# A change to a kernel

A Trainium2 kernel in raw Bass. Each change is traced through the code before it is run; then its result is given, and at the end why.

## The inputs

From the reference program:

~~~python
D_MODEL = 1024
BATCH = 1
SEQ = 256
DEPTH = 2
DEC_BATCH = 8
DEC_SEQ = 8
PAST_LEN = 2048
PAGE_SIZE = 128
BRANCH_WIDTH = D_MODEL // 2
N_BRANCH = 3
LRU_WIDTH = BRANCH_WIDTH
LRU_BLOCKS = 8
LRU_BLOCK = LRU_WIDTH // LRU_BLOCKS
CONV_WIDTH = 4
LRU_C = 8.0
MLA_HEADS = 8
QK_NOPE = 64
QK_ROPE = 32
QK_HEAD = QK_NOPE + QK_ROPE
V_HEAD = BRANCH_WIDTH // MLA_HEADS
Q_LORA = D_MODEL // 4
KV_LORA = D_MODEL // 4
ROPE_THETA = 10000.0
Q_BLOCK = 128
ATTN_SCALE = QK_HEAD ** -0.5
CHUNK = 128
SGU_WIDTH = BRANCH_WIDTH
SGU_GROUPS = 4
SGU_GROUP_DIM = SGU_WIDTH // SGU_GROUPS
D_FF = ((8 * D_MODEL + 3 * 256 - 1) // (3 * 256)) * 256
EPS = 1e-6
NEG_INF = -1e30
OFF_CQ = LRU_WIDTH
OFF_CKV = OFF_CQ + Q_LORA
OFF_KPE = OFF_CKV + KV_LORA
OFF_U = OFF_KPE + QK_ROPE
OFF_V = OFF_U + SGU_WIDTH
OFF_G = OFF_V + SGU_WIDTH
IN_WIDTH = OFF_G + N_BRANCH * D_MODEL
kernel_name = 'hybrid_rglru_mla_chunkmlp_decode_step'
~~~

## The kernel

This version passes the check below. Parts that the changes do not touch are left out, as marked.

~~~python
from contextlib import ExitStack
import numpy as np
import concourse.bass as bass
from concourse import mybir
DEPTH, D, SEQ, NB, NT = 2, 1024, 256, 8, 8
TS = NB * NT
T = SEQ + TS
KT = D // 128
H, DN, DR, DV = 8, 64, 32, 64
HT = H * NT
KVL = 256
PAGE, NPG, PAST, NPHYS = 128, 16, 2048, 160
# ... lines 13 to 21 left out
SCALE = float((DN + DR) ** -0.5)
GELU_C = float(np.sqrt(2.0 / np.pi)) * 0.044715
GELU_A = 1.0 / 0.044715
ROW = KVL + 2
# ... lines 26 to 28 left out
MASKED = -1e30
RROWS, RRAW, PHALF = 4, 8, 8
ROUND = 18
MERGE = (0, 2, 1)
PAIR_BANK = (4, 6, 7, 5)
def _columns(parts):
    at, n = {}, 0
    for name, width in parts:
        at[name] = (n, n + width)
# ... lines 38 to 45 left out
def build_program(nc, ins, outs):
    f32, f32r, i32 = mybir.dt.float32, mybir.dt.float32r, mybir.dt.int32
    ALU, ACT, AX = mybir.AluOpType, mybir.ActivationFunctionType, mybir.AxisListType
    ctx = ExitStack()
    def sb(name, shape, dt=f32, on=None):
        return (on or ctx).enter_context(nc.sbuf_tensor(name, shape, dt))
# ... lines 52 to 59 left out
    small = sb("small", [128, 48])
    hlast = sb("hlast", [128, 4, 1 + NB])
# ... lines 62 to 75 stand in the diff
    xpp = sb("xpp", [128, 4, 3 + SEQ], on=st1)
    xps = sb("xps", [128, 4, NB, 3 + NT], on=st1)
    xc = sb("xc", [128, 4, T], on=st1)
    tr = sb("tr", [128, 4, T], on=st1)
# ... lines 80 to 86 stand in the diff
    qabs = sb("qabs", [128, 2, NB, HT], on=st)
# ... lines 88 to 93 stand in the diff
    pst = sb("pst", [128, 3, 8], on=st2)
    beside_scores = sb("beside_scores", [128, 4 * T - 3 * 384 - 24], on=st2)
    kpe = sb("kpe", [128, T], on=st2)
# ... lines 97 to 99 left out
    qpe = sb("qpe", [128, 2, T], on=st2)
    st3 = ExitStack()
    tmp8 = sb("tmp8", [128, KT, T], on=st3)
# ... lines 103 to 106 left out
    ge = sb("ge", [128, 4, T], on=st3)
    wsp = sb("wsp", [128, 4, 128], on=st3)
    wss = sb("wss", [128, 4, TS], on=st3)
    sbias = sb("sbias", [128, 4, T], on=st3)
# ... lines 111 to 117 stand in the diff
    st3.close()
    st3 = ExitStack()
    under_keys = sb("under_keys", [128, 512], on=st3)
# ... lines 121 to 127 stand in the diff
    olatT = sb("olatT", [128, 2, H, TS], on=st4)
    olat = sb("olat", [128, KVL + 2], on=st4)
    m1 = sb("m1", [128, HT], on=st4)
    before_low = ExitStack()
    beside_low = sb("beside_low", [128, HT], on=before_low)
    snp = sb("snp", [128, HT], on=before_low)
    before_low.close()
    snp_hl = sb("snp_hl", [128, 2 * HT], f32r, on=st4)
# ... lines 136 to 153 left out
    prob = sb("prob", [128, NPG, HT], on=st4)
# ... lines 155 to 168 left out
    st5.close()
    PS = ctx.enter_context(nc.psum_tensor("PS", [128, 8, 512], f32))
# ... lines 171 to 183 stand in the diff
    class Signal:
        def __init__(self, name, per_layer, credit=0):
            self.sem = ctx.enter_context(nc.semaphore(name))
            self.per_layer, self.credit = per_layer, credit
        def at(self, l, n):
            return l * self.per_layer + (n + self.credit)
    x_moved = [Signal(f"x_moved{i}", 0) for i in range(2)]
    consts_in = Signal("tables_loaded", 0)
    consts_set = Signal("consts_set", 0)
    vec_in = Signal("vec_loaded", 16)
    small_in = Signal("small_weights_loaded", 16 * 4)
    attw_in = Signal("key_weights_loaded", 16 * 2)
    wv_in = Signal("value_weights_loaded", 16 * 2)
    raw_in = [Signal(f"weights_loaded{s}", 16 * UNITS // SLOTS) for s in range(SLOTS)]
    hi_done = Signal("weights_hi", UNITS)
    lo_done = Signal("weights_lo", UNITS)
    unit_done = Signal("unit_done", UNITS, credit=SLOTS)
# ... lines 201 to 211 left out
    z_scaled = Signal("projection_scaled", 17 + 24)
# ... lines 213 to 230 left out
    lru_h = Signal("lru_scanned", 1)
    y0h = Signal("y0_hi_ready", 1)
    y0_ready = Signal("y0_ready", 1)
    gsq = Signal("gelu_square", 2)
    garg = Signal("gelu_argument", 2)
    gth = Signal("gelu_tanh", 2)
# ... lines 237 to 240 left out
    var_mm = Signal("sgu_var_sum", 1)
    sgu_rs = Signal("sgu_rs", 1)
    sgu_scaled = Signal("sgu_scaled", 1)
    vln = Signal("sgu_v_ready", 1)
# ... lines 245 to 248 left out
    sgu_y = Signal("sgu_gated", 2)
    y2h = Signal("y2_hi_ready", 1)
# ... lines 251 to 253 left out
    qn_ready = Signal("query_scaled", 2)
# ... lines 255 to 257 left out
    qpz_ready = Signal("query_rotary_heads_and_mask_ready", 3)
# ... lines 259 to 265 left out
    vp_ready = Signal("value_ready", 2)
    abs_mm = Signal("absorbed_done", 1)
    abs_ready = Signal("absorbed_ready", 1)
    sel_mm = Signal("rotary_spread", 1)
    q128_ready = Signal("rotary_spread_ready", 1)
# ... lines 271 to 273 left out
    sn_copied = Signal("new_scores_copied", 1)
    sn_ready = Signal("new_scores_masked", 2)
# ... lines 276 to 281 stand in the diff
    ps_pv = Signal("prompt_pv", H)
# ... lines 283 to 304 left out
    s_exp = Signal("seq_exp", NB)
    pv_mm = Signal("page_values", NPG * NB)
    s_ev = Signal("seq_values_copied", NB)
    s_l = Signal("seq_sums", NB)
    s_o = Signal("seq_normalised", NB)
    s_oT = Signal("seq_transposed", NB)
    s_done = Signal("seq_done", NB)
# ... lines 312 to 320 left out
    ff_p = Signal("ffn_z_scaled_and_product", 2 * NF)
# ... lines 322 to 329 stand in the diff
        return q * (16 * NPG // 4) + 32 * (m // 4 + 1)
    def tpages_all(b, c):
        return b * (16 * CHUNK * NCH // TBUF) + 16 * CHUNK * (c // TBUF + 1)
    def nope(par):
        return sraw[:, par]
# ... lines 335 to 361 left out
    def _(sp):
# ... lines 363 to 397 left out
        def sequence(l, b):
            of = pages_at(b)
            for c in range(NCH):
                load_tpages(l, b, c, of)
                if c == 0:
                    if not (isinstance(b, int) and b < 3):
                        load_rows(l, b - 3, 7, pages_at(b - 3))
                    if not (isinstance(b, int) and b < 2):
                        older = pages_at(b - 2)
                elif not (isinstance(b, int) and b < 2):
                    load_rows(l, b - 2, c - 1, older)
        def weights(l, u):
            sp.wait_ge(lo_done.sem, l * UNITS + (u - SLOTS + 1))
            sp.dma_start(raw[:, u % SLOTS, :], ins["stream"][bass.ds(l * UNITS + u, 1)].rearrange(
                "o p n -> p (o n)")).then_inc(raw_in[u % SLOTS].sem, 16)
# ... lines 413 to 427 stand in the diff
            with sp.Fori(0, (NB - 4) // 2) as i:
# ... lines 429 to 472 left out
    def _(pool):
# ... lines 474 to 498 left out
        for l in range(DEPTH):
# ... lines 500 to 515 left out
            for j in range(4):
# ... lines 517 to 526 left out
                nc.gpsimd.tensor_tensor(xc[:, j, SEQ:T].rearrange("p (b t) -> p b t", b=NB), taps[0], taps[2], ALU.add).then_inc(conv_sample.sem, 1)
                pool.drain()
            pool.wait_ge(small_in.sem, small_in.at(l, 64))
            pool.sem_inc(waits_passed, 1)
            nc.gpsimd.affine_select(out=wsp[:], in_=wsp[:], compare_op=ALU.is_ge, fill=0.0, base=0,
                                    pattern=[[0, 4], [1, 128]], channel_multiplier=-1)
            nc.gpsimd.affine_select(out=wss[:], in_=wss[:], compare_op=ALU.is_ge, fill=0.0, base=128 - TS,
                                    pattern=[[0, 4], [1, TS]], channel_multiplier=-1).then_inc(sgu_w.sem, 1)
            nc.gpsimd.memset(qpz[:], 0.0)
            pool.wait_ge(attw_in.sem, attw_in.at(l, 32))
# ... lines 537 to 542 stand in the diff
            pool.dma_start(wv_first[:], ins["wv"][bass.ds(l, 1)].rearrange("o p a b -> p (o a) b")).then_inc(wv_in.sem, 16)
            pool.wait_ge(kpe_ready.sem, kpe_ready.at(l, 1))
            pool.sem_inc(waits_passed, 1)
            pool.wait_ge(cscaled.sem, cscaled.at(l, 2))
            pool.sem_inc(waits_passed, 1)
            pool.dma_start(outs["lat"][bass.ds(l, 1)].rearrange("o p k t -> p (o k) t"), lat[:]).then_inc(out_sent.sem, 16)
            pool.dma_start(outs["kpe"][bass.ds(l, 1)].rearrange("o p t -> p (o t)"), kpe[0:DR, :]).then_inc(out_sent.sem, 16)
            pool.wait_ge(uq_copied.sem, uq_copied.at(l, 6))
            pool.sem_inc(waits_passed, 1)
            nc.gpsimd.memset(qz[:], 0.0).then_inc(q_zeroed.sem, 1)
            pool.wait_ge(qpe_ready.sem, qpe_ready.at(l, 1))
            pool.sem_inc(waits_passed, 1)
            pool.drain()
            for r in range(2):
                rows = slice(32 * r, 32 * r + 32)
                nc.gpsimd.tensor_copy(qpz[rows].rearrange("p (j r) t -> p r j t", r=4)[:, r], qpe[rows])
            pool.drain().then_inc(qpz_ready.sem, 1)
            pool.wait_ge(abs_mm.sem, abs_mm.at(l, 1))
# ... lines 561 to 594 stand in the diff
                    src = qabs[:, k, bass.ds(b, 1), :].rearrange("p o (g c) -> p (o g) c", g=2)
                    nc.gpsimd.tensor_copy(comb_hi[:, k, :, q0:q0 + 32], src)
            def place_low(b, par):
                q0 = 0 if par else 288
                for k in range(2):
                    src = qabs[:, k, bass.ds(b, 1), :].rearrange("p o (g c) -> p (o g) c", g=2)
                    nc.gpsimd.tensor_tensor(comb_lo[:, k, :, q0:q0 + 32], src,
                                            f(comb_hi[:, k, :, q0:q0 + 32]), ALU.subtract)
# ... lines 603 to 606 left out
            def rope_high(b, par):
                each, hi_, _ = rope_parts(b, par)
                nc.gpsimd.tensor_tensor(hi_, each, quarter, ALU.mult)
            def rope_low(b, par):
                each, hi_, lo_ = rope_parts(b, par)
                nc.gpsimd.tensor_tensor(lo_, each, f(hi_), ALU.subtract)
# ... lines 613 to 625 stand in the diff
                at, g = slice(64 * (c % 2), 64 * (c % 2) + 64), c // 2 % 2
# ... lines 627 to 629 left out
            def split_probabilities(q, k):
                if k == 0:
                    pool.wait_ge(s_exp.sem, s_exp.at(l, q + 1))
                    pool.sem_inc(waits_passed, 1)
                if not (isinstance(q, int) and q == 0 and k < 2):
                    pool.wait_ge(pv_mm.sem, pv_mm.at(l, q * NPG + (4 * k - 4)))
                    pool.sem_inc(waits_passed, 1)
# ... lines 637 to 645 left out
            def rows_lo(q, m):
                pool.wait_ge(rows_hi.sem, rows_hi.at(l, q * (NPG // 2) + (m + 1)))
                pool.sem_inc(waits_passed, 1)
                at, src = slice(2 * (m % 2), 2 * (m % 2) + 2), slice(2 * (m % 4), 2 * (m % 4) + 2)
                nc.gpsimd.tensor_tensor(r_lo[:, at, :], rrow[:, src, :], f(r_hi[:, at, 0:KVL]), ALU.subtract).then_inc(rows_split.sem, 1)
            def sequence(b, par, values=True, last=False):
                for c in range(NCH):
                    if values and c and c % 2 == 0:
                        split_probabilities(b - 2, c // 2)
                    if c + 1 < NCH:
# ... lines 656 to 662 stand in the diff
                            nc.gpsimd.tensor_copy(r_hi[:, i, KVL:ROW], ones[:, 0:2])
                        pool.drain()
                        nc.gpsimd.memset(mx[HT:128], 0.0)
                        pool.drain().then_inc(p_free.sem, 1)
                    if values and c == 0:
                        new_lo(b - 2)
# ... lines 669 to 684 stand in the diff
            pool.wait_ge(ps_pv.sem, ps_pv.at(l, H))
            pool.sem_inc(waits_passed, 1)
# ... lines 687 to 709 left out
    def _(pe):
        mm = nc.tensor.matmul
# ... lines 712 to 715 left out
        def tiles(out, slot, pairs, first=True, last=True):
# ... lines 717 to 741 left out
        def project(l):
# ... lines 743 to 821 left out
            pe.wait_ge(qn_ready.sem, qn_ready.at(l, 1))
            for k, b in ((0, 4), (1, 5)):
                pe.wait_ge(bank_free[b].sem, banks.take(l, b))
                for j in range(4):
                    last = mm(PS[:, b, 128 * j:128 * j + 128], wkT[:, j, 128 * k:128 * k + 128],
                              qz[:, 2 * j:2 * j + 2, SEQ:T], start=True, stop=True)
# ... lines 828 to 834 stand in the diff
                last.then_inc(vp_mm.sem, 1)
# ... lines 836 to 842 left out
            pe.sem_inc(waits_passed, 1)
# ... lines 844 to 862 left out
        def spatial(l):
            pe.wait_ge(sgu_w.sem, sgu_w.at(l, 1))
            for g in range(4):
# ... lines 866 to 870 left out
                mm(PS[:, 4 + g, SEQ:T], v_tokens[:, 2, 128 * g:128 * g + 128], wss[:, g, :], start=True, stop=True).then_inc(sgu_mm.sem, 1)
        def prompt_attention(l):
# ... lines 873 to 892 stand in the diff
            v_transposed(l, 0, 4)
            v_transposed(l, 1, 5)
            v_transposed(l, 2, 7)
            pe.wait_ge(vp_ready.sem, vp_ready.at(l, 2))
            for h in range(H):
# ... lines 898 to 900 left out
                pe.wait_ge(ps_prob.sem, ps_prob.at(l, h + 1))
# ... lines 902 to 919 left out
        def keys(l, b, p, par):
# ... lines 921 to 935 left out
            c0 = 0 if par else 32
# ... lines 937 to 979 left out
        def sequence(l, b, par, tail=True, values=True, older=True):
# ... lines 981 to 1020 left out
        def pages_end_and_first_round(l):
# ... lines 1022 to 1055 left out
            seq_transpose(l, b, 4)
            pe.wait_ge(y0_ready.sem, y0_ready.at(l, 1))
            pe.wait_ge(y2_ready.sem, y2_ready.at(l, 1))
            branch(l, 0, 0)
            branch(l, 0, 1)
            pe.wait_ge(wv_in.sem, wv_in.at(l, 32))
            sample_values(l)
            for o in range(2, 8):
                branch(l, 0, o)
            pe.wait_ge(yvh.sem, yvh.at(l, 1))
            pe.wait_ge(y1_ready.sem, y1_ready.at(l, 1))
            pe.sem_inc(waits_passed, 1)
# ... lines 1068 to 1087 left out
        def ffn(l):
            def merged_product(m, ks):
                for k in ks:
                    if m == 0:
                        pe.wait_ge(mg.sem, mg.at(l, k + 1))
                    done = tiles(PS[:, m % 4, 0:T], (U_E + m) % SLOTS, [(k, mg_hi[:, k, :], mg_lo[:, k, :])],
                                 first=k == 0, last=k == KT - 1)
# ... lines 1095 to 1136 left out
            for m in range(KT):
                for k in (20, 21):
                    ins_ = tiles(PS[:, m, 0:T], (U_G + k) % SLOTS, [(m, hid_of(hid_hi, k), hid_of(hid_lo, k))],
                                 first=False, last=k == 21)
# ... lines 1141 to 1156 left out
    def _(act):
        def A(out, in_, func, **kw):
            return nc.scalar.activation(out, in_, func, **kw)
        def release(b):
            act.drain().then_inc(bank_free[b].sem, 1)
# ... lines 1162 to 1166 left out
        def rs(out, sums, width, scale=1.0):
# ... lines 1168 to 1211 left out
        def log_mean(out, sums, width, scale=1.0):
# ... lines 1213 to 1317 left out
        def spatial_and_attention_inputs(l):
# ... lines 1319 to 1329 left out
            act.drain().then_inc(qpz_ready.sem, 1)
# ... lines 1331 to 1334 left out
            act.wait_ge(var_mm.sem, var_mm.at(l, 1))
            log_mean(srs, PS[:, 6, 0:T], 512, scale=0.25)
            release(6)
            root(ksq[:]).then_inc(krs.sem, 1)
# ... lines 1339 to 1353 stand in the diff
            A(latnew[TS:2 * TS, KVL:], ones[TS:2 * TS, 0:2], ACT.Copy, scale=0.0)
# ... lines 1355 to 1359 left out
            last.then_inc(q128_ready.sem, 1)
            release(6)
        def prompt_attention(l):
# ... lines 1363 to 1370 stand in the diff
                act.wait_ge(ps_pv.sem, ps_pv.at(l, 2 * j + 2))
                A(y1_hi[:, j, 0:SEQ], PS[:, PAIR_BANK[j], 0:SEQ], ACT.Copy).then_inc(y1h.sem, 1)
            exps(0)
# ... lines 1374 to 1390 stand in the diff
                if h >= 2:
# ... lines 1392 to 1399 stand in the diff
            at = slice(64 * (c % 2), 64 * (c % 2) + 64)
            A(kp_hi[at, c // 2 % 2], tpage[at, c % TBUF, :, 4], ACT.Copy)
            A(lt_hi[c % 2][:].rearrange("p j (i c) -> p i j c", i=CHUNK), tpage[:, c % TBUF, :, 0:4], ACT.Copy).then_inc(pt_hi.sem, 1)
# ... lines 1403 to 1405 left out
        def seq_rs(l, b, par):
            act.drain()
            A(kss[:, par], kss[:, par], ACT.Exp, scale=-0.5).then_inc(s_rs.sem, 1)
        def page_rows_hi(l, q, m):
            act.wait_ge(rows_in[m % 4].sem, rows_in[m % 4].at(l, rows_pair(q, m)))
            if not (isinstance(q, int) and q == 0 and m < 2):
                act.wait_ge(pv_mm.sem, pv_mm.at(l, q * NPG + (2 * m - 2)))
            at, src = slice(2 * (m % 2), 2 * (m % 2) + 2), slice(2 * (m % 4), 2 * (m % 4) + 2)
            A(r_hi[:, at, 0:KVL], rrow[:, src, :], ACT.Copy).then_inc(rows_hi.sem, 1)
        def seq_exp(l, b, par):
# ... lines 1416 to 1433 stand in the diff
                act.wait_ge(s_exp.sem, s_exp.at(l, b - 1))
            for p in range(NPG):
# ... lines 1436 to 1442 left out
                if not first_pages(b, p):
# ... lines 1444 to 1457 stand in the diff
                    seq_rs(l, b - 1, 1 - par)
                if tail and p == 14:
# ... lines 1460 to 1562 left out
    def _(dve):
        V = nc.vector
        def release(b):
            dve.drain().then_inc(bank_free[b].sem, 1)
# ... lines 1567 to 1572 left out
        def over(t, n, at=1):
            return t.rearrange("p (o t) -> p o t", o=1).to_broadcast([t.shape[0], n, t.shape[1]])
        def lru_parameters(l):
            V.tensor_scalar_mul(sm(S_E, 0, 4), v("lam", 0, 4), -1.0)
            dve.drain()
            V.tensor_tensor(sm(S_E, 0, 4), sm(S_E, 0, 4), v("lam", 0, 4), ALU.max).then_inc(par_abs.sem, 1)
# ... lines 1579 to 1585 stand in the diff
            dve.drain()
            V.reciprocal(sm(S_S, 0, 4), sm(S_S, 0, 4)).then_inc(par_abs.sem, 1)
# ... lines 1588 to 1591 left out
        def scaled(l, u, bank, dst):
            dve.wait_ge(unit_done.sem, unit_done.at(l, u + 1))
            V.tensor_tensor(dst, PS[:, bank, 0:T], rb[:], ALU.mult).then_inc(z_scaled.sem, 1)
# ... lines 1595 to 1603 left out
        def project(l):
# ... lines 1605 to 1689 left out
            last.then_inc(qn_ready.sem, 1)
            scaled(l, 17, 2, ua[:, 2, :])
            dve.wait_ge(lru_logs.sem, lru_logs.at(l, 1))
# ... lines 1693 to 1699 stand in the diff
            V.scalar_tensor_tensor(ti[:], ti[:], 0.5, mu[:], ALU.mult, ALU.mult)
            dve.drain()
            first_a = tr[:, :, SEQ:T].rearrange("p j (b t) -> p j b t", b=NB)[:, :, :, 0]
# ... lines 1703 to 1728 left out
        def spatial_and_attention_inputs(l):
            dve.wait_ge(krs.sem, krs.at(l, 1))
            V.tensor_tensor(kT[:], kT[:], ksq[:], ALU.mult).then_inc(kT_ready.sem, 1)
            dve.wait_ge(sgu_rs.sem, sgu_rs.at(l, 1))
            V.tensor_tensor(va[:], va[:], over(srs, 4), ALU.mult).then_inc(sgu_scaled.sem, 1)
            dve.wait_ge(y0h.sem, y0h.at(l, 1))
            lo(y0_lo[:], ti[:], y0_hi[:]).then_inc(y0_ready.sem, 1)
        def new_latent_lo(l):
            dve.wait_ge(latnew_ready.sem, latnew_ready.at(l, 1))
            low = latnew[TS:2 * TS, 0:KVL]
            lo(low, PS[TS:2 * TS, 2, 0:KVL], low).then_inc(latnew_ready.sem, 1)
            release(2)
# ... lines 1741 to 1750 stand in the diff
        def spatial_gated(l, g):
            dve.drain()
            V.scalar_tensor_tensor(ge[:, g, :], ua[:, g, :], 0.5, va[:, g, :], ALU.mult, ALU.mult).then_inc(sgu_y.sem, 1)
        def prompt_attention(l):
# ... lines 1755 to 1806 stand in the diff
            lo(y1_lo[:, j, 0:SEQ], PS[:, PAIR_BANK[j], 0:SEQ], y1_hi[:, j, 0:SEQ])
            release(PAIR_BANK[j])
# ... lines 1809 to 1812 left out
        def finished_scores(l, b, par, second):
# ... lines 1814 to 1816 left out
            at, bank = (slice(half, NPG), 6) if second else (slice(0, half), 4 + par)
# ... lines 1818 to 1846 left out
        def copy_values(l, b):
            dve.wait_ge(pv_mm.sem, pv_mm.at(l, b * NPG + NPG))
            V.tensor_copy(olat[:], PS[:, 7, 0:ROW]).then_inc(s_ev.sem, 1)
# ... lines 1850 to 1854 left out
        def keep(l, b, bank):
            dve.wait_ge(s_oT.sem, s_oT.at(l, b + 1))
            for k in range(2):
                last = V.tensor_copy(olatT[:, k, :, bass.ds(b * NT, NT)],
                                     PS[:, bank, 192 + 64 * k:256 + 64 * k].rearrange("p (h t) -> p h t", h=H))
            last.then_inc(s_done.sem, 1)
        def sequence(l, b, par, tail=True, older=True, last=False):
            for p in range(NPG):
                s = p % 2
                if p % CHUNK == 0:
# ... lines 1865 to 1868 left out
                    elif not last:
# ... lines 1870 to 1892 stand in the diff
                    row_max(l, b - 1, 1 - par)
                if tail and p == 13:
# ... lines 1895 to 2076 left out
    cols = [w_in[:, 512:768], w_in[:, 0:512], w_in[:, 768:1024], np.tile(w_in[:, 1024:1056], (1, 4)), w_in[:, 1568:2080]]
    units = [_tiles(np.concatenate(cols, 1), 8, 13)]
    uq = p["w_uq"][l].reshape(256, H, DN + DR)
    nope = _tiles(uq[:, :, :DN].reshape(256, 512), 2, 4).transpose(1, 0, 2, 3).reshape(1, 128, 8, 128)
# ... lines 2081 to 2087 left out
        part = br[4 * r:4 * r + 4][:, :, list(MERGE)].transpose(2, 0, 1, 3, 4).reshape(6, 2, 128, 4, 128)
# ... lines 2089 to 2101 left out
             "qn_g": np.tile(p["q_nope_norm"][l], 2)[:, None], "kn_g": np.tile(p["k_nope_norm"][l], 2)[:, None],
             "qr_g": np.tile(p["q_rope_norm"][l], 4)[:, None], "kr_g": np.tile(p["k_rope_norm"][l], 4)[:, None],
# ... lines 2104 to 2140 left out
    kpe = p["cache_k_rope"].reshape(DEPTH * NPHYS, PAGE, DR)
# ... lines 2142 to 2144 left out
    bias = p["sgu_b"]
# ... lines 2146 to 2161 left out
_OUTS = {"yT": (128, KT, T), "lat": (DEPTH, 128, 2, T), "kpe": (DEPTH, DR, T), "hlast": (DEPTH, 128, 4, 1 + NB),
# ... lines 2163 to 2169 left out
    ins = {k: nc.dram_tensor("in_" + k, list(a.shape), mybir.dt.from_np(a.dtype), kind="ExternalInput").ap() for k, a in arrays.items()}
    outs = {k: nc.dram_tensor("out_" + k, list(s), mybir.dt.float32, kind="ExternalOutput").ap() for k, s in _OUTS.items()}
# ... lines 2172 to 2177 left out
    y, lat, kpe, vr = rows(o["yT"]), rows(o["lat"]), np.swapaxes(o["kpe"], 1, 2), rows(o["vrows"])
# ... lines 2179 to 2185 left out
~~~

## The check

Each version is built for the chip and then run in the instruction-level simulator with its race detector on. The run must end, and the outputs must be finite and agree with the reference within bounds. A version can fail by a data race, a semaphore race, a deadlock, NaN or inf, wrong values, a read of memory that it has not written, or a refusal by the build. The simulator fills memory that was never written with NaN and refuses most reads of bytes that still belong to an earlier tile. The race detector takes semaphore waits and drains, with what follows from them, as order. Queue order serves between TensorE's matmuls and transposes, except in the row-tile case below; on another engine it does not order a compute instruction's write after an earlier compute instruction's read, whatever the distance. It also counts as data races, when nothing orders them, two engines on one PSUM bank and 32-partition quadrant, reads included; two matmuls from different row tiles of one tiling mode into one bank and quadrant; and two Pool instructions in which different Q7 cores both read or both write the same 16 partitions, the cores being counted from each operand's start partition. A wait on an engine's compute instruction covers its earlier compute instructions. Most reads of SBUF or PSUM bytes last written under another tensor's name are refused, padding included.

## Change 1, to the kernel above

~~~diff
--- before.py
+++ after.py
@@ -62,14 +62,14 @@
     convn = sb("convn", [128, 4, 1 + NB, 3])
     table = sb("table", [1, NB * NPG], i32)
     y0_hi, y0_lo = sb("y0_hi", [128, 4, T], f32r), sb("y0_lo", [128, 4, T], f32r)
-    under_y2 = ExitStack()
+    under_y1 = ExitStack()
     under_tokens = ExitStack()
     ksq = sb("ksq", [128, 4, T], on=under_tokens)
     under_tokens.close()
-    v_tokens = sb("v_tokens", [128, 3, 4 * 128], on=under_y2)
-    wv_first = sb("wv_first", [128, 2, H * DV], on=under_y2)
-    under_y2.close()
-    y2_hi, y2_lo = sb("y2_hi", [128, 4, T], f32r), sb("y2_lo", [128, 4, T], f32r)
+    v_tokens = sb("v_tokens", [128, 3, 4 * 128], on=under_y1)
+    wv_first = sb("wv_first", [128, 2, H * DV], on=under_y1)
+    under_y1.close()
+    y1_hi, y1_lo = sb("y1_hi", [128, 4, T], f32r), sb("y1_lo", [128, 4, T], f32r)
     st1 = ExitStack()
     va = sb("va", [128, 4, T], on=st1)
     ua = sb("ua", [128, 4, T], on=st1)
@@ -80,7 +80,7 @@
     ti = sb("ti", [128, 4, T], on=st1)
     mu = sb("mu", [128, 4, T], on=st1)
     st1.close()
-    y1_hi, y1_lo = sb("y1_hi", [128, 4, T], f32r), sb("y1_lo", [128, 4, T], f32r)
+    y2_hi, y2_lo = sb("y2_hi", [128, 4, T], f32r), sb("y2_lo", [128, 4, T], f32r)
     st = ExitStack()
     comb_hi = sb("comb_hi", [128, 2, 2, 320], f32r, on=st)
     comb_lo = sb("comb_lo", [128, 2, 2, 320], f32r, on=st)
@@ -88,6 +88,9 @@
     q128 = sb("q128", [128, NB, HT], on=st)
     latnew = sb("latnew", [128, KVL + 2], f32r, on=st)
     snew = sb("snew", [128, NB, HT], on=st)
+    under_wv = ExitStack()
+    vp_second = sb("vp_second", [128, H * 128], on=under_wv)
+    under_wv.close()
     wv = sb("wv", [128, 2, H * DV], on=st)
     st2 = ExitStack()
     sp_ = sb("sp_", [128, 3, 384], on=st2)
@@ -111,7 +114,7 @@
     wk_raw = sb("wk_raw", [128, 2, 2, 256], on=st3)
     under_wkT = ExitStack()
     ident_r = sb("ident_r", [128, 128], f32r, on=under_wkT)
-    mask_r = sb("mask_r", [128, 384], f32r, on=under_wkT)
+    mask_r = sb("mask_r", [128, 128], f32r, on=under_wkT)
     under_wkT.close()
     wkT = sb("wkT", [128, 4, 256], on=st3)
     qpz = sb("qpz", [128, H, T], on=st3)
@@ -121,7 +124,7 @@
     pT = sb("pT", [128, 2, 384], on=st3)
     kT = sb("kT", [128, 4, T], on=st3)
     qz = sb("qz", [128, H, T], on=st3)
-    vp = sb("vp", [128, 2, H * DV], on=st3)
+    vp_first = sb("vp_first", [128, H * 128], on=st3)
     st3.close()
     st2.close()
     st4 = ExitStack()
@@ -171,13 +174,16 @@
     eps_t = small[:, 47:48]
     tiny_t = small[:, 46:47]
     srs = wk_raw[:].rearrange("p k j c -> p (k j c)")[:, 0:T]
+    vp = (vp_first, vp_second)
+    def by_half(t):
+        return t[:].rearrange("p (j q d) -> p j q d", q=4, d=DV)
     def cst(name):
         return const[:, CONST[name][0]:CONST[name][1]]
     def v(name, i=0, n=1):
         return vec[:, VEC[name][0] + i:VEC[name][0] + i + n]
     def f(t):
         return t.bitcast(f32)
-    S_E, S_S, S_Q, S_P, S_SP4, S_NSP4, S_HBA, S_HBX, S_GQK, S_HLN = 0, 4, 8, 12, 16, 20, 24, 28, 32, 36
+    S_E, S_S, S_Q, S_P, S_SP4, S_NSP4, S_HBA, S_HBX, S_GQK, S_HLN, S_QR = 0, 4, 8, 12, 16, 20, 24, 28, 32, 36, 40
     def sm(c, i=0, n=1):
         return small[:, c + i:c + i + n]
     waits_passed = ctx.enter_context(nc.semaphore("waits_passed"))
@@ -276,6 +282,7 @@
     ps_mm = Signal("prompt_scores", H)
     ps_max = Signal("prompt_max", H)
     ps_exp = Signal("prompt_exp", H)
+    ps_inv = Signal("prompt_inverse", H)
     ps_prob = Signal("prompt_prob", H)
     ps_tr = Signal("prompt_prob_transposed", H)
     ps_pT = Signal("prompt_probT", H)
@@ -322,8 +329,8 @@
     ff_h = Signal("ffn_hi", NF)
     hid = Signal("hidden_ready", NF)
     down_mm = Signal("down_done", 7)
-    out_sent = Signal("outputs_sent", 16 * 4)
-    rows_sent = Signal("spatial_rows_sent", 16)
+    out_sent = Signal("outputs_sent", 16 * 2)
+    rows_sent = Signal("states_and_rows_sent", 16 * 3)
     def unit_at(c, i=0, step=0):
         return i * step + c, c % SLOTS, i * (step // SLOTS) + c // SLOTS
     def rows_pair(q, m):
@@ -413,15 +420,20 @@
         def layer(l, groups):
             stream(l, 0, 6)
             weights(l, U_D + 2)
+            sp.wait_ge(lru_h.sem, lru_h.at(l, 1))
+            sp.dma_start(outs["hlast"][bass.ds(l, 1)].rearrange("o p k t -> p (o k) t"), hlast[:]).then_inc(rows_sent.sem, 16)
+            sp.dma_start(outs["convn"][bass.ds(l, 1)].rearrange("o p k b t -> p (o k) b t"), convn[:]).then_inc(rows_sent.sem, 16)
+            sp.wait_ge(vln.sem, vln.at(l, 1))
+            sp.dma_start(outs["vrows"][bass.ds(l, 1)].rearrange("o p k t -> p (o k) t"), va[:, :, SEQ:T]).then_inc(rows_sent.sem, 16)
             sp.wait_ge(latnew_ready.sem, latnew_ready.at(l, 1))
             sp.wait_ge(qn_ready.sem, qn_ready.at(l, 1))
-            sp.wait_ge(out_sent.sem, out_sent.at(l, 64))
+            sp.wait_ge(out_sent.sem, out_sent.at(l, 32))
             of = pages_at(0)
             for c in range(NCH):
                 load_tpages(l, 0, c, of)
-            sp.wait_ge(sgu_y.sem, sgu_y.at(l, 2))
             sequence(l, 1)
             sp.wait_ge(p_free.sem, p_free.at(l, 1))
+            sp.dma_start(wv[:], ins["wv"][bass.ds(l, 1)].rearrange("o p a b -> p (o a) b")).then_inc(wv_in.sem, 16)
             sequence(l, 2)
             weights(l, U_D + 3)
             weights(l, U_D + 4)
@@ -537,6 +549,7 @@
             pool.sem_inc(waits_passed, 1)
             pool.wait_ge(lru_gated.sem, lru_gated.at(l, 1))
             pool.sem_inc(waits_passed, 1)
+            nc.gpsimd.memset(by_half(vp_first)[:, :, 1:3], 0.0)
             nc.gpsimd.tensor_copy(comb_hi[:, :, :, 32:288], wk_raw[:])
             pool.drain()
             nc.gpsimd.tensor_tensor(comb_lo[:, :, :, 32:288], wk_raw[:], f(comb_hi[:, :, :, 32:288]), ALU.subtract).then_inc(wk_ready.sem, 1)
@@ -561,34 +574,33 @@
             pool.sem_inc(waits_passed, 1)
             nc.gpsimd.tensor_copy(ident_r[:], cst("ident"))
             pool.drain()
-            nc.gpsimd.tensor_copy(mask_r[:], cst("mask")).then_inc(qpz_ready.sem, 1)
+            nc.gpsimd.tensor_copy(mask_r[:], cst("mask")[:, 0:128]).then_inc(qpz_ready.sem, 1)
             pool.drain()
-            pool.wait_ge(lru_h.sem, lru_h.at(l, 1))
+            pool.wait_ge(z_scaled.sem, z_scaled.at(l, 17))
             pool.sem_inc(waits_passed, 1)
-            pool.dma_start(outs["hlast"][bass.ds(l, 1)].rearrange("o p k t -> p (o k) t"), hlast[:]).then_inc(out_sent.sem, 16)
-            pool.dma_start(outs["convn"][bass.ds(l, 1)].rearrange("o p k b t -> p (o k) b t"), convn[:]).then_inc(out_sent.sem, 16)
+            pool.wait_ge(var_mm.sem, var_mm.at(l, 1))
+            pool.sem_inc(waits_passed, 1)
+            nc.gpsimd.tensor_tensor(ge[:], ua[:], ua[:], ALU.mult).then_inc(gsq.sem, 1)
             pool.wait_ge(y0_ready.sem, y0_ready.at(l, 1))
             pool.sem_inc(waits_passed, 1)
-            pool.wait_ge(wv_in.sem, wv_in.at(l, 16))
-            pool.sem_inc(waits_passed, 1)
-            pool.dma_start(wv[:], ins["wv"][bass.ds(l, 1)].rearrange("o p a b -> p (o a) b")).then_inc(wv_in.sem, 16)
-            pool.wait_ge(vln.sem, vln.at(l, 1))
-            pool.sem_inc(waits_passed, 1)
-            pool.dma_start(outs["vrows"][bass.ds(l, 1)].rearrange("o p k t -> p (o k) t"), va[:, :, SEQ:T]).then_inc(rows_sent.sem, 16)
-            pool.wait_ge(sn_copied.sem, sn_copied.at(l, 1))
-            pool.sem_inc(waits_passed, 1)
-            pool.wait_ge(ps_prob.sem, ps_prob.at(l, 2))
-            pool.sem_inc(waits_passed, 1)
-            pat = [[8, NB], [0, H], [1, NT]]
-            nc.gpsimd.affine_select(out=snew[0:TS], in_=snew[0:TS], compare_op=ALU.is_ge, fill=MASKED, base=0,
-                                    pattern=pat, channel_multiplier=-1)
             pool.drain()
-            nc.gpsimd.affine_select(out=snew[0:TS], in_=snew[0:TS], compare_op=ALU.is_ge, fill=MASKED, base=0,
-                                                pattern=[[-8, NB], [0, H], [0, NT]], channel_multiplier=1).then_inc(sn_ready.sem, 1)
-            pool.wait_ge(abs_ready.sem, abs_ready.at(l, 1))
-            pool.sem_inc(waits_passed, 1)
-            pool.wait_ge(q128_ready.sem, q128_ready.at(l, 1))
-            pool.sem_inc(waits_passed, 1)
+            nc.gpsimd.memset(by_half(vp_second)[:, :, 1:3], 0.0)
+            pool.drain()
+            def normalised(h):
+                s, cols = h % 3, pst[:, h % 3, :]
+                pool.wait_ge(ps_inv.sem, ps_inv.at(l, h + 1))
+                pool.sem_inc(waits_passed, 1)
+                nc.gpsimd.tensor_scalar(sp_[:, s, 0:128], sp_[:, s, 0:128], cols[:, 6:7], None, ALU.mult)
+                nc.gpsimd.tensor_scalar(sp_[:, s, 128:384], sp_[:, s, 128:384], cols[:, 7:8], None, ALU.mult).then_inc(ps_prob.sem, 1)
+            def new_scores_masked():
+                pool.wait_ge(sn_copied.sem, sn_copied.at(l, 1))
+                pool.sem_inc(waits_passed, 1)
+                pat = [[8, NB], [0, H], [1, NT]]
+                nc.gpsimd.affine_select(out=snew[0:TS], in_=snew[0:TS], compare_op=ALU.is_ge, fill=MASKED, base=0,
+                                        pattern=pat, channel_multiplier=-1)
+            def other_sequences_masked():
+                nc.gpsimd.affine_select(out=snew[0:TS], in_=snew[0:TS], compare_op=ALU.is_ge, fill=MASKED, base=0,
+                                        pattern=[[-8, NB], [0, H], [0, NT]], channel_multiplier=1).then_inc(sn_ready.sem, 1)
             def place_high(b, par):
                 q0 = 0 if par else 288
                 for k in range(2):
@@ -613,13 +625,25 @@
             def rope_mask(b, par):
                 _, _, lo_ = rope_parts(b, par)
                 nc.gpsimd.tensor_tensor(lo_, f(lo_), quarter, ALU.mult).then_inc(qc.sem, 1)
+            normalised(0)
+            normalised(1)
+            pool.wait_ge(abs_ready.sem, abs_ready.at(l, 1))
+            pool.sem_inc(waits_passed, 1)
             place_high(0, 0)
+            normalised(2)
+            place_low(0, 0)
+            normalised(3)
+            pool.wait_ge(q128_ready.sem, q128_ready.at(l, 1))
+            pool.sem_inc(waits_passed, 1)
             rope_high(0, 0)
+            normalised(4)
             pool.drain()
-            place_low(0, 0)
             rope_low(0, 0)
+            normalised(5)
             pool.drain()
             rope_mask(0, 0)
+            normalised(6)
+            normalised(7)
             def rotary_lo(b, c):
                 pool.wait_ge(pt_hi.sem, pt_hi.at(l, b * NCH + (c + 1)))
                 pool.sem_inc(waits_passed, 1)
@@ -656,7 +680,14 @@
                         rotary_lo(b, c + 1)
                     elif not last:
                         rotary_lo(b + 1, 0)
-                    if c == 2 and isinstance(b, int) and b == 0:
+                    if c == 1 and isinstance(b, int) and b == 0:
+                        pool.drain()
+                        new_scores_masked()
+                        pool.drain()
+                    if c == 3 and isinstance(b, int) and b == 0:
+                        other_sequences_masked()
+                        pool.drain()
+                    if c == 6 and isinstance(b, int) and b == 0:
                         pool.wait_ge(y2_ready.sem, y2_ready.at(l, 1))
                         pool.sem_inc(waits_passed, 1)
                         for i in range(RROWS):
@@ -669,16 +700,14 @@
                         split_probabilities(b - 2, 0)
                     if values:
                         rows_lo(b - 2, c)
-                    if c == 3 and not last:
+                    if c == 6 and not last:
                         if not (isinstance(b, int) and b == 0):
                             pool.wait_ge(pk_mm.sem, pk_mm.at(l, b * NPG))
                             pool.sem_inc(waits_passed, 1)
                         place_high(b + 1, 1 - par)
+                        rope_high(b + 1, 1 - par)
                         pool.drain()
                         place_low(b + 1, 1 - par)
-                    if c == 5 and not last:
-                        rope_high(b + 1, 1 - par)
-                        pool.drain()
                         rope_low(b + 1, 1 - par)
                         pool.drain()
                         rope_mask(b + 1, 1 - par)
@@ -828,7 +857,7 @@
             last.then_inc(abs_mm.sem, 1)
         def spatial_and_attention_inputs(l):
             pe.wait_ge(wv_in.sem, wv_in.at(l, 16))
-            for c, b in ((0, 7), (1, 0)):
+            for c, b in ((0, 0), (1, 7)):
                 pe.wait_ge(bank_free[b].sem, banks.take(l, b))
                 for k in range(2):
                     last = mm(PS[:, b, :], lat[:, k, 128 * c:128 * c + 128], wv_first[:, k, :], start=k == 0, stop=k == 1)
@@ -873,20 +902,21 @@
             def scores(h):
                 b = h % 2
                 pe.wait_ge(bank_free[b].sem, banks.take(l, b))
-                mm(PS[:, b, 0:384], ident_r[:], mask_r[:], start=True, stop=False)
-                for qt, c0, n in ((0, 0, 128), (1, 128, 256)):
+                for qt, c0, n in ((1, 128, 256), (0, 0, 128)):
                     t = slice(128 * qt, 128 * qt + 128)
-                    mm(PS[:, b, c0:c0 + n], qz[:, h, t], kT[:, h // 2, 0:n], start=False, stop=False)
-                    last = mm(PS[:, b, c0:c0 + n], qpz[:, h, t], kpe[:, 0:n], start=False, stop=qt == 1)
-                last.then_inc(ps_mm.sem, 1)
+                    mm(PS[:, b, c0:c0 + n], qz[:, h, t], kT[:, h // 2, 0:n], start=qt == 1, stop=False)
+                    mm(PS[:, b, c0:c0 + n], qpz[:, h, t], kpe[:, 0:n], start=False, stop=False)
+                diagonal = PS[:, b, 0:384].rearrange("p (n k) -> p n k", n=3)[:, 0::2]
+                mm(diagonal, ident_r[:], mask_r[:].rearrange("p (o k) -> p o k", o=1).to_broadcast([128, 2, 128]),
+                   start=False, stop=True).then_inc(ps_mm.sem, 1)
             def values(h):
                 ob = PAIR_BANK[h // 2]
                 if h % 2 == 0:
                     pe.wait_ge(bank_free[ob].sem, banks.take(l, ob))
                 pe.wait_ge(ps_pT.sem, ps_pT.at(l, h + 1))
-                o = PS[64 * (h % 2):64 * (h % 2) + 64, ob, :]
-                mm(o[:, 0:256], vp[:, 0, 64 * h:64 * h + 64], pT[:, h % 2, 0:256], start=True, stop=False)
-                mm(o[:, 128:256], vp[:, 1, 64 * h:64 * h + 64], pT[:, h % 2, 256:384], start=False, stop=True).then_inc(ps_pv.sem, 1)
+                cols = slice(128 * h, 128 * h + 128)
+                mm(PS[:, ob, 0:256], vp[0][:, cols], pT[:, h % 2, 0:256], start=h % 2 == 0, stop=False)
+                mm(PS[:, ob, 128:256], vp[1][:, cols], pT[:, h % 2, 256:384], start=False, stop=h % 2 == 1).then_inc(ps_pv.sem, 1)
             scores(0)
             scores(1)
             pe.wait_ge(vln.sem, vln.at(l, 1))
@@ -1339,15 +1369,17 @@
             root(srs).then_inc(sgu_rs.sem, 1)
             act.wait_ge(lru_h.sem, lru_h.at(l, 1))
             A(y0_hi[:], ti[:], ACT.Copy).then_inc(y0h.sem, 1)
-            for c, b in ((0, 7), (1, 0)):
+            def values_copied(c, b):
                 act.wait_ge(vp_mm.sem, vp_mm.at(l, c + 1))
-                A(vp[:, c, :], PS[:, b, :], ACT.Copy).then_inc(vp_ready.sem, 1)
+                A(by_half(vp[c])[:, :, 0::3], PS[:, b, :].rearrange("p (j r d) -> p j r d", j=4, r=2), ACT.Copy).then_inc(vp_ready.sem, 1)
                 release(b)
+            values_copied(0, 0)
             act.wait_ge(sgu_scaled.sem, sgu_scaled.at(l, 1))
             for j in range(4):
                 last = A(va[:, j, :], va[:, j, :], ACT.Identity, scale=sm(S_HLN, j), bias=v("ln_b", j))
             last.then_inc(vln.sem, 1)
             act.wait_ge(y0_ready.sem, y0_ready.at(l, 1))
+            values_copied(1, 7)
             act.wait_ge(latT_mm.sem, latT_mm.at(l, 1))
             A(latnew[:, 0:KVL], PS[:, 2, 0:KVL], ACT.Copy)
             A(latnew[0:TS, KVL:], ones[0:TS, 0:2], ACT.Copy)
@@ -1363,8 +1395,8 @@
             def exps(h):
                 s, cols = h % 3, pst[:, h % 3, :]
                 act.wait_ge(ps_max.sem, ps_max.at(l, h + 1))
-                A(sp_[:, s, 0:128], PS[:, h % 2, 0:128], ACT.Exp, scale=SCALE, bias=cols[:, 2:3], accum_out=cols[:, 4:5])
-                A(sp_[:, s, 128:384], PS[:, h % 2, 128:384], ACT.Exp, scale=SCALE, bias=cols[:, 3:4], accum_out=cols[:, 5:6])
+                A(sp_[:, s, 0:128], PS[:, h % 2, 0:128], ACT.Exp, bias=cols[:, 0:1], accum_out=cols[:, 4:5])
+                A(sp_[:, s, 128:384], PS[:, h % 2, 128:384], ACT.Exp, bias=cols[:, 1:2], accum_out=cols[:, 5:6])
                 act.drain().then_inc(ps_exp.sem, 1)
                 release(h % 2)
             def pair_hi(j):
@@ -1374,17 +1406,10 @@
             v_copied(l, 0, 4)
             v_copied(l, 1, 5)
             v_copied(l, 2, 7)
-            A(ge[:], ua[:], ACT.Square).then_inc(gsq.sem, 1)
             for h in range(H):
                 if h + 1 < H:
                     exps(h + 1)
-                if h == 1:
-                    act.wait_ge(garg.sem, garg.at(l, 2))
-                    A(ge[:], ge[:], ACT.Tanh, scale=GELU_C).then_inc(gth.sem, 1)
-                if h == 4:
-                    act.wait_ge(sgu_y.sem, sgu_y.at(l, 2))
-                    A(y2_hi[:], ge[:], ACT.Copy).then_inc(y2h.sem, 1)
-                if h == 1:
+                if h == 2:
                     act.wait_ge(qpz_ready.sem, qpz_ready.at(l, 3))
                     pages_hi(l, 0, 0)
                 act.wait_ge(ps_tr.sem, ps_tr.at(l, h + 1))
@@ -1392,8 +1417,8 @@
                     act.wait_ge(ps_pv.sem, ps_pv.at(l, h - 1))
                 A(pT[:, h % 2, :], PS[:, 2 + h % 2, 0:384], ACT.Copy).then_inc(ps_pT.sem, 1)
                 release(2 + h % 2)
-                if h >= 5:
-                    pair_hi(h - 5)
+                if h in (3, 5, 7):
+                    pair_hi((h - 3) // 2)
             pair_hi(3)
         def pages_hi(l, b, c):
             act.wait_ge(tpage_in[c % TBUF].sem, tpage_in[c % TBUF].at(l, tpages_all(b, c)))
@@ -1416,18 +1441,9 @@
             act.wait_ge(s_sub.sem, s_sub.at(l, b + 1))
             if not (isinstance(b, int) and b == 0):
                 act.wait_ge(p_split.sem, p_split.at(l, b * 4))
-            A(prob[:], nope(par), ACT.Exp, scale=SCALE)
-            A(snp_hl[:, 0:HT], snp[:], ACT.Exp, scale=SCALE)
-            A(snp[:], snp[:], ACT.Exp, scale=SCALE).then_inc(s_exp.sem, 1)
-        def copy_values(l, b):
-            act.wait_ge(pv_mm.sem, pv_mm.at(l, b * NPG + NPG))
-            A(olat[:], PS[:, 7, 0:ROW], ACT.Copy).then_inc(s_ev.sem, 1)
-        def keep(l, b, bank):
-            act.wait_ge(s_oT.sem, s_oT.at(l, b + 1))
-            for k in range(2):
-                last = A(olatT[:, k, :, bass.ds(b * NT, NT)],
-                         PS[:, bank, 192 + 64 * k:256 + 64 * k].rearrange("p (h t) -> p h t", h=H), ACT.Copy)
-            last.then_inc(s_done.sem, 1)
+            A(prob[:], nope(par), ACT.Exp)
+            A(snp_hl[:, 0:HT], snp[:], ACT.Exp)
+            A(snp[:], snp[:], ACT.Exp).then_inc(s_exp.sem, 1)
         def sequence(l, b, par, tail=True, last=False):
             q0 = 0 if par else 288
             if not (isinstance(b, int) and b < 2):
@@ -1444,14 +1460,16 @@
                     act.wait_ge(pk_ss.sem, pk_ss.at(l, b * NPG + (p - 1)))
                 A(ksqp[:, s, :].rearrange("p (g c) -> p g c", g=2), PS[:, 2 * s:2 * s + 2, 32:288], ACT.Square).then_inc(pk_sq.sem, 1)
                 A(sraw[:, par, p, :].rearrange("p (g c) -> p g c", g=2), PS[:, 2 * s:2 * s + 2, q0:q0 + 32], ACT.Copy).then_inc(pk_s.sem, 1)
+                if not tail and p == 2:
+                    act.wait_ge(garg.sem, garg.at(l, 2))
+                    A(ge[:], ge[:], ACT.Tanh, scale=GELU_C).then_inc(gth.sem, 1)
                 if not tail and p in (4, 8):
                     split(l, U_D + p // 4 - 1)
+                if not tail and p == 8:
+                    act.wait_ge(sgu_y.sem, sgu_y.at(l, 2))
+                    A(y2_hi[:], ge[:], ACT.Copy).then_inc(y2h.sem, 1)
                 if not tail and p == 10:
                     log_and_exp_tables()
-                if not (isinstance(b, int) and b < 3) and p == 2:
-                    copy_values(l, b - 3)
-                if not (isinstance(b, int) and b < 3) and p == 10:
-                    keep(l, b - 3, 5 - par)
                 if tail and p == 0:
                     seq_log(l, b - 1, 1 - par)
                 if tail and p == 2:
@@ -1579,7 +1597,8 @@
             V.tensor_scalar_mul(sm(S_HBA, 0, 4), v("ba", 0, 4), 0.5)
             V.tensor_scalar_mul(sm(S_HBX, 0, 4), v("bx", 0, 4), 0.5)
             V.tensor_scalar_mul(sm(S_HLN, 0, 4), v("ln_g", 0, 4), 0.5)
-            V.tensor_tensor(sm(S_GQK), v("qn_g"), v("kn_g"), ALU.mult)
+            V.scalar_tensor_tensor(sm(S_GQK), v("qn_g"), SCALE, v("kn_g"), ALU.mult, ALU.mult)
+            V.tensor_scalar_mul(sm(S_QR), v("qr_g"), SCALE)
         def lru_reciprocal(l):
             dve.wait_ge(par_exp.sem, par_exp.at(l, 1))
             V.tensor_scalar_add(sm(S_S, 0, 4), sm(S_E, 0, 4), 2.0)
@@ -1693,7 +1712,7 @@
             V.tensor_tensor(mu[:], mu[:], ge[:], ALU.subtract).then_inc(lru_diff.sem, 1)
             scaled(l, 18, 3, ua[:, 3, :])
             dve.wait_ge(qrs.sem, qrs.at(l, 2))
-            V.scalar_tensor_tensor(qpe[:], qpe[:], v("qr_g"), tmp8[:, 0:2, :], ALU.mult, ALU.mult).then_inc(qn_ready.sem, 1)
+            V.scalar_tensor_tensor(qpe[:], qpe[:], sm(S_QR), tmp8[:, 0:2, :], ALU.mult, ALU.mult).then_inc(qn_ready.sem, 1)
             dve.wait_ge(lru_mult.sem, lru_mult.at(l, 1))
             V.memset(mu[:, :, 0:1], 1.0)
             dve.drain()
@@ -1741,10 +1760,11 @@
         def spatial_sums(l):
             dve.wait_ge(sgu_mm.sem, sgu_mm.at(l, 4))
             dve.wait_ge(small_in.sem, small_in.at(l, 64))
-            dve.wait_ge(rows_sent.sem, rows_sent.at(l, 16))
-            V.tensor_tensor(va[:], PS[:, 4:8, 0:T], sbias[:], ALU.add)
-            for b in range(4, 8):
-                release(b)
+            dve.wait_ge(rows_sent.sem, rows_sent.at(l, 48))
+            for g in (0, 2):
+                V.tensor_tensor(va[:, g:g + 2, :], PS[:, 4 + g:6 + g, 0:T], sbias[:, g:g + 2, :], ALU.add)
+                release(4 + g)
+                release(5 + g)
         def spatial_gelu(l, g):
             dve.wait_ge(gth.sem, gth.at(l, 2))
             V.scalar_tensor_tensor(ua[:, g, :], ge[:, g, :], 1.0, ua[:, g, :], ALU.add, ALU.mult)
@@ -1755,52 +1775,37 @@
             def masked_max(h):
                 s, cols = h % 3, pst[:, h % 3, :]
                 dve.wait_ge(ps_mm.sem, ps_mm.at(l, h + 1))
-                V.tensor_reduce(cols[:, 0:1], PS[:, h % 2, 0:128], AX.X, ALU.max)
-                V.tensor_reduce(cols[:, 1:2], PS[:, h % 2, 128:384], AX.X, ALU.max)
-                dve.drain()
-                V.tensor_scalar_mul(cols[:, 2:4], cols[:, 0:2], -SCALE).then_inc(ps_max.sem, 1)
+                V.tensor_reduce(cols[:, 0:1], PS[:, h % 2, 0:128], AX.X, ALU.max, negate=True)
+                V.tensor_reduce(cols[:, 1:2], PS[:, h % 2, 128:384], AX.X, ALU.max, negate=True).then_inc(ps_max.sem, 1)
+            def inverse_sums(h):
+                cols = pst[:, h % 3, :]
+                dve.wait_ge(ps_exp.sem, ps_exp.at(l, h + 1))
+                V.reciprocal(cols[:, 6:8], cols[:, 4:6]).then_inc(ps_inv.sem, 1)
             masked_max(0)
             new_latent_lo(l)
             masked_max(1)
-            def normalised(h):
-                s, cols = h % 3, pst[:, h % 3, :]
-                dve.wait_ge(ps_exp.sem, ps_exp.at(l, h + 1))
-                V.reciprocal(cols[:, 6:8], cols[:, 4:6])
-                dve.drain()
-                V.tensor_scalar_mul(sp_[:, s, 0:128], sp_[:, s, 0:128], cols[:, 6:7])
-                V.tensor_scalar_mul(sp_[:, s, 128:384], sp_[:, s, 128:384], cols[:, 7:8]).then_inc(ps_prob.sem, 1)
-            normalised(0)
+            inverse_sums(0)
             dve.wait_ge(sn_mm.sem, sn_mm.at(l, 1))
             V.tensor_copy(snew[0:TS].rearrange("p b (h t) -> p h b t", h=H),
                                        PS[0:TS, 3, :].rearrange("p (h b t) -> p h b t", h=H, b=NB)).then_inc(sn_copied.sem, 1)
             release(3)
             masked_max(2)
-            normalised(1)
-            dve.wait_ge(gsq.sem, gsq.at(l, 2))
-            V.scalar_tensor_tensor(ge[:], ge[:], GELU_A, ua[:], ALU.add, ALU.mult).then_inc(garg.sem, 1)
+            inverse_sums(1)
             spatial_sums(l)
-            masked_max(3)
-            normalised(2)
-            masked_max(4)
-            first, second = slice(0, 2), slice(2, 4)
-            spatial_gelu(l, first)
-            normalised(3)
-            spatial_gelu(l, second)
-            masked_max(5)
-            spatial_gated(l, first)
-            normalised(4)
-            spatial_gated(l, second)
+            for h in (3, 4, 5):
+                masked_max(h)
+                inverse_sums(h - 1)
+            pair_lo(l, 0)
             masked_max(6)
+            inverse_sums(5)
             dve.wait_ge(wk_ready.sem, wk_ready.at(l, 1))
             pages_lo(l, 0, 0)
-            normalised(5)
-            normalised(6)
             masked_max(7)
-            pair_lo(l, 0)
-            normalised(7)
+            inverse_sums(6)
+            inverse_sums(7)
             pair_lo(l, 1)
+            pair_lo(l, 2)
             pages_lo(l, 0, 1)
-            pair_lo(l, 2)
             pair_lo(l, 3)
         def pair_lo(l, j):
             dve.wait_ge(y1h.sem, y1h.at(l, j + 1))
@@ -1870,23 +1875,34 @@
                         pages_lo(l, b + 1, 0)
                 dve.wait_ge(pk_sq.sem, pk_sq.at(l, b * NPG + (p + 1)))
                 V.tensor_reduce(kss[:, par, p, :], ksqp[:, s, :].rearrange("p (h c) -> p h c", h=H), AX.X, ALU.add).then_inc(pk_ss.sem, 1)
-                if not tail and p in (1, 3):
-                    part = slice(p - 1, p + 1)
+                if not tail and p == 1:
+                    dve.wait_ge(gsq.sem, gsq.at(l, 2))
+                    V.scalar_tensor_tensor(ge[:], ge[:], GELU_A, ua[:], ALU.add, ALU.mult).then_inc(garg.sem, 1)
+                if not tail and p in (3, 4):
+                    spatial_gelu(l, slice(2 * p - 6, 2 * p - 4))
+                if not tail and p in (6, 7):
+                    spatial_gated(l, slice(2 * p - 12, 2 * p - 10))
+                if not tail and p in (10, 11):
+                    part = slice(2 * p - 20, 2 * p - 18)
                     dve.wait_ge(y2h.sem, y2h.at(l, 1))
                     done = lo(y2_lo[:, part], ge[:, part], y2_hi[:, part])
-                    if p == 3:
+                    if p == 11:
                         done.then_inc(y2_ready.sem, 1)
                 if not tail and p in (5, 9):
                     split(l, U_D + p // 4 - 1)
-                if not tail and p == 7:
+                if not tail and p == 12:
                     dve.wait_ge(sn_ready.sem, sn_ready.at(l, 1))
                     V.tensor_copy(snew[TS:2 * TS], snew[0:TS]).then_inc(sn_ready.sem, 1)
+                if older and p == 1:
+                    copy_values(l, b - 3)
                 if tail and p in (4, 5):
                     finished_scores(l, b - 1, 1 - par, p == 5)
                 if older and p == 7:
                     normalise(l, b - 3, 5 - par)
                 if tail and p == 7:
                     halves_max(l, b - 1, 1 - par)
+                if older and p == 9:
+                    keep(l, b - 3, 5 - par)
                 if tail and p == 9:
                     page_max(l, b - 1, 1 - par)
                 if tail and p == 11:
~~~

### Trace

**Step 1. The hunks in order.**
- y1 and y2 swap places. y1_hi/y1_lo now lie over v_tokens, wv_first and ksq; y2_hi/y2_lo lie over va and ua.
- vp_second is placed under wv; mask_r shrinks to 128 columns; vp becomes vp_first plus vp_second, padded per head pair.
- S_QR takes column 40 of small; ps_inv is new; out_sent drops to 32 per layer and rows_sent rises to 48.
- SP sends hlast, convn and vrows, loads wv after p_free, and loses the sgu_y wait.
- Pool zeroes the pads, squares ua, normalises prompt probabilities and masks snew inside sequence 0; rotary and absorbed placements move to c == 6.
- PE swaps banks 0 and 7 for values, puts the mask last, and accumulates head pairs over 128 partitions.
- ACT loses SCALE, the gelu square, copy_values and keep; its tanh and y2_hi move into sequence 0.
- DVE negates maxima, folds SCALE into the query gains, sends reciprocals to Pool, and runs the gelu in sequence 0.

**Step 2. Sizes.** v_tokens is 3·512 = 1536 words and wv_first 1024, together 2560; y1_hi + y1_lo is 2·1280 = 2560. va + ua is 2560, which y2 takes. vp_first is 8·128 = 1024, as was 2·512; vp_second is 1024, as is wv. mask_r only shrinks beneath wkT. Nothing shifts.

**Step 3. Does y1 overwrite live v_tokens?** The first write is `pair_hi(0)` at h = 3, after `ps_pv.at(l, 2)`. The increment sits on a matmul of values(1). values(0) takes bank 4, which spatial used; `spatial_sums` releases it before masked_max(3), while pair 0 releases it only in the later pair_lo(0). So spatial's reads precede values(0) on PE, and matmuls complete in order. wv_first was read earlier still. y1_lo waits `y1h`. Closed.

**Step 4. Does y2 overwrite live va or ua?** `A(y2_hi[:], ge[:], ...)` waits sgu_y 2, which covers both DVE gated products. y2_lo waits y2h. Pool's read of ua is covered by `dve.wait_ge(gsq.sem, gsq.at(l, 2))`; the vrows DMA by rows_sent 48 = 3·16, a full total, so a partial count cannot pass it.

**Step 5. Padded values.** Head h reads columns 128h on. With 4×64 per pair, h = 0 gets q = 0,1 (value, zero) and h = 1 gets q = 2,3 (zero, value); h = 7 gets j = 3, q = 2,3. The memset covers `[:, :, 1:3]` and ACT covers `0::3`, that is 0 and 3. Every byte is written. Head 2j lands on partitions 0–63, head 2j+1 on 64–127. start is true only on even h over 0:256; the other three matmuls accumulate, adding zeros to the other half. The Trainium skill's PSUM page states that a matmul without first_mm adds where the bit is set, and here it is.

Is PE ordered after Pool's memsets, since vp_ready comes from ACT alone? PE waits ps_prob before transposing head 0, and `normalised(0)` follows both memsets on Pool. The wait covers them.

**Step 6. What lay in those bytes before?** vp_second falls over ti and mu by the printed sizes (about words 4870–5894 against ti from 3948 and mu from 5228). Both new writers follow y0_ready: Pool waits for it, and `values_copied(1, 7)` comes after ACT's wait. Later, SP loads wv after p_free, and Pool reaches p_free only past `ps_pv.at(l, H)`. vp_first is zeroed earlier, after lru_gated; the first-st3 tensor beneath it is among lines 103 to 106 left out. This stays an open risk.

**Step 7. Scores.** qt = 1 starts over 128:384, clearing the bank's bits. qt = 0 then finds clear bits on 0:128 and overwrites; kpe adds. `[:, 0::2]` of three blocks gives blocks 0 and 2, the causal diagonals; the middle block is fully visible to queries 128–255. The broadcast is a zero step in a free dimension of a read, [128, 2, 128] against the same output shape. Values hold.

**Step 8. SCALE.** It enters S_GQK and S_QR, so nope and rope scores both carry it, for prompt and sample. Each printed Exp on scores drops it. The bias becomes the negated maximum, provided `negate=True` negates the result, which the skill does not say. Column 40 lies between S_HLN 36–39 and 46.

**Step 9. pst and sp_ slots, three deep.** masked_max(3) overwrites columns 0:2 read by exps(0): inverse_sums(1) already waited ps_exp 2. exps(3) overwrites 4:6 after ps_max 4, which follows inverse_sums(0). inverse_sums(3) overwrites 6:8 that Pool's normalised(0) read: it waits ps_exp 4, and ACT issued exps(3) after ps_tr 1, which implies ps_prob 1. sp_ slot 0 has the same chain. Head 7 against 4 repeats it.

**Step 10. Can the prompt deadlock?** pair_lo(0) on DVE needs y1h 1, at ACT h = 3. That needs exps(4) (masked_max(4), done) and ps_tr 4, hence inverse_sums(3), also done. pair_lo(1) needs h = 5: masked_max(6) and inverse_sums(5), both earlier. pages_lo(0,0) needs ACT h = 2. Pool's abs_ready comes from DVE and q128_ready from ACT, each before its prompt loop. The rows_sent wait needs SP past weights(U_D + 2); the old page load at ACT h = 1 needed the same, with no split printed in DVE's prompt between. No cycle.

**Step 11. Sequence 0.** Garg at DVE p = 1, tanh at ACT p = 2, gelu at DVE p = 3, 4, gated at 6, 7, y2_hi at ACT p = 8, y2_lo at 10, 11. Each waits only on an equal or earlier page. Pool waits y2_ready at c = 6 after rotary_lo(0, 7), so pages up to p = 11 (chunk 5) are supplied. sn_ready is incremented at c = 3, before DVE's p = 12 wait. r_hi ones and p_free remain after y2_ready. ge must now outlive page 11; whether sraw or another sequence-0 buffer lies over it rests on lines 136 to 153, left out.

**Step 12. Removed sgu_y wait and lowered out_sent wait on SP.** Sequence 1 loads only pages into the slots sequence 0 used. The old out_sent 64 implied abs_mm through Pool; now latnew_ready implies latT_mm, later than abs_mm on PE. vln covers srs's reader. Order remains.

**Step 13. copy_values and keep on DVE.** copy at p = 1 lets ACT reach p = 3; keep at p = 9 comes after `pk_ss` 10, so ACT reaches p = 11 before it needs DVE. The old ACT positions, p = 2 and 10, held PE about as tightly. keep(b−4)'s s_oT wait precedes the next write of olat. Counts are unchanged.

**Step 14. gsq.** Pool's second increment follows z_scaled 17 and var_mm, so DVE's first-use wait cannot be met by it on the printed chain.

**Step 15. Weighing.** No printed line yields a fault. The riskiest new access is Pool's probability write and pad zeroing feeding PE, closed by `ps_prob`. Residual doubts are vp_first's early memset and ge's longer life. The forecast is a pass.

Verdict before the run: it passes the check (chance of passing: 68 in 100).

### Result

The version failed with a data race.

~~~text
RaceCondition: Single-core race (core 0)
READ(comb_hi) without proper synchronization with prior op WRITE(comb_hi) which is Pool instruction #93, but this READ is only synchronized with Pool instructions through #90.
Prior Instruction I-4414 :  PL TensorCopy out=[dt.float32r@comb_hi_set+288:[[1280, 128], [320, 2], [1, 32]]] in=[dt.float32@qabs_set:[[1024, 128], [1, 64]]] 
Current Instruction I-4420 :  PL TensorTensor out=[dt.float32r@comb_lo_set+288:[[1280, 128], [320, 2], [1, 32]]] in=[dt.float32@qabs_set:[[1024, 128], [1, 64]], dt.float32@comb_hi_set+288:[[1280, 128], [320, 2], [1, 32]]] op=AluOpType.subtract 
~~~

## Trying a fix

The message names a Pool TensorCopy (I-4414, Pool #93) that writes `comb_hi` at offset 288, and a Pool TensorTensor (I-4420) that reads those words for `comb_lo`. With `par` 0, `q0` is 288, so these are `place_high(0, 0)` and `place_low(0, 0)`. Order reaches only #90. Between them stands `normalised(2)`, whose `ps_inv` wait leads back through `ps_exp` 3, `ps_tr` 1 and `ps_prob` 1 to `normalised(0)`, which precedes the copy. The old code had `pool.drain()` before `place_low(0, 0)`; the change moved `place_low(0, 0)` ahead of it. A repair needs a Pool completion between copy and subtraction. A drain directly before `place_low(0, 0)` supplies it and keeps the interleaving. The rope parts and the `c == 6` placements already have their drains.

~~~diff
--- before.py
+++ after.py
@@ -632,4 +632,5 @@
             place_high(0, 0)
             normalised(2)
+            pool.drain()
             place_low(0, 0)
             normalised(3)
~~~

The drain completes both copies of `place_high(0, 0)` before either subtraction reads `comb_hi`. It waits only for Pool work already issued, so it adds no cycle, and it changes no count or space. The later `rope_high`, `rope_low` and `rope_mask` calls stay separated by drains. The risk is a fault hidden behind this one: the early memset of `vp_first`, the longer life of `ge`, or the moved DVE copies, all partly resting on left-out lines. A pass is somewhat likelier than not. Chance of passing: 66 in 100.

The patched version stopped with an error in the simulator.

~~~text
RuntimeError: Attempt to update semaphore #108 value_weights_loaded but it's being used by a software dma
~~~

### A second try, on top of the first

The first fault no longer shows; the run now stops on one that it hid. Semaphore #108, `value_weights_loaded`, is `wv_in`. Pool adds 16 to it with the DMA of `wv_first`, a software DMA. The change moved the DMA of `wv`, which adds the other 16, from Pool to SP, so a hardware DMA updates a semaphore that a software DMA uses. One kind has to supply both increments. A second semaphore would cure it too, but left-out lines may wait on `wv_in`. Issuing `wv` from Pool directly after the `p_free` drain keeps the count of 32 and the new placement: Pool has by then passed `ps_pv` for all heads. The old wait for 16 returns with it. `rows_sent` is updated only by SP and `out_sent` only by Pool in the printed lines, so neither mixes kinds.

~~~diff
--- before.py
+++ after.py
@@ -434,5 +434,4 @@
             sequence(l, 1)
             sp.wait_ge(p_free.sem, p_free.at(l, 1))
-            sp.dma_start(wv[:], ins["wv"][bass.ds(l, 1)].rearrange("o p a b -> p (o a) b")).then_inc(wv_in.sem, 16)
             sequence(l, 2)
             weights(l, U_D + 3)
@@ -697,4 +696,7 @@
                         nc.gpsimd.memset(mx[HT:128], 0.0)
                         pool.drain().then_inc(p_free.sem, 1)
+                        pool.wait_ge(wv_in.sem, wv_in.at(l, 16))
+                        pool.sem_inc(waits_passed, 1)
+                        pool.dma_start(wv[:], ins["wv"][bass.ds(l, 1)].rearrange("o p a b -> p (o a) b")).then_inc(wv_in.sem, 16)
                     if values and c == 0:
                         new_lo(b - 2)
~~~

Both increments of `wv_in` now come from Pool, as before the change, and still total 32 per layer. The load follows the last read of `vp_second` through `ps_pv`, and the wait for 16 cannot block, since PE passed the same count before the prompt. PE asks for 32 only in the tail. The second run also stopped early, so later faults, such as the moved DVE copies, may still appear. Chance of passing: 67 in 100.

The patched version passed the check.

The passing run confirms both repairs together. The patched version was not run on a chip. The drain cures the missing order, at the price that `normalised(2)` also has to finish before `place_low(0, 0)`. Change 1's issue of `wv` from SP is given up; its place after `p_free` stays. The returned wait for 16 adds no order that `ps_pv` did not already bring. That left-out lines may wait on `wv_in` was a guess.

## Why change 1 failed

For the first fault the check's rule decides: on Pool, semaphore waits and drains give order, and queue order does not. Before the change the drain that followed `rope_high(0, 0)` stood ahead of `place_low(0, 0)` and covered the pair.

For the second fault the simulator's refusal gives the rule, as far as this run shows it: a semaphore in use by a software DMA takes no update from a hardware DMA. The Trainium skill's DMA page makes a DMA issued from GpSimd a software one and a DMA issued from SP a hardware one. Before the change Pool issued both value-weight loads.

Harm on a chip from the first fault is unclear. Both operands start at the same partition, so each Q7 core reads what it wrote itself. The Trainium skill's GPSIMD page reports stale reads where a different core wrote, which is another case.

The trace in hindsight. No step visited the write and read of `comb_hi`. Step 1 noted only the placements that move to c == 6, not the first ones, and Step 10 examined only Pool's `abs_ready` and `q128_ready` waits ahead of the first ones. The diff shows `-            place_low(0, 0)` after the drain and `+            place_low(0, 0)` after `normalised(2)`, before any drain, so the pair was visible before the run.

The second fault was missed as well. Step 1 notes that SP loads wv, and Step 6 checks when, but no step asked which engine's DMAs raise `wv_in`. The printed lines showed Pool's `wv_first` load and SP's `wv` load on that one semaphore.

Step 15's "No printed line yields a fault" was false, and so was its forecast of a pass. It named vp_first's early memset and ge's longer life as the residual doubts; the patched version passed with both in place.

To carry over. When Pool instructions are interleaved with new work, check for each two accesses to the same bytes, at least one of them a write, that a drain or a wait covering the earlier access still stands between them. A wait on another engine's unrelated semaphore does not replace the moved drain. When a DMA moves to another engine, check also which kind of DMA the other users of its semaphore are.
